# A change to a kernel

A Trainium2 kernel in Tile. Each change is traced through the code before it is run; then its result is given, and at the end why.

## The inputs

From the reference program:

~~~python
D_MODEL = 1024
BATCH = 1
SEQ = 512
DEPTH = 1
CHUNK = 64
QBLK = 128
ATT_HEADS = 16
ATT_HEAD_DIM = 64
ATT_WIDTH = ATT_HEADS * ATT_HEAD_DIM
POOL_WINDOWS = (2, 4, 8, 16)
POOL_GROUPS = len(POOL_WINDOWS)
POOL_WIDTH = D_MODEL
POOL_GROUP_DIM = POOL_WIDTH // POOL_GROUPS
SSM_EXPAND = 2
SSM_INNER = SSM_EXPAND * D_MODEL
SSM_HEAD_DIM = 64
SSM_HEADS = SSM_INNER // SSM_HEAD_DIM
SSM_GROUPS = 4
SSM_HEADS_PER_GROUP = SSM_HEADS // SSM_GROUPS
SSM_STATE = 128
SSM_CONV = 4
SSM_CONV_DIM = SSM_INNER + 2 * SSM_GROUPS * SSM_STATE
N_BRANCHES = 3
N_EXPERTS = 16
N_EXPERT_GROUPS = 4
EXPERTS_PER_GROUP = N_EXPERTS // N_EXPERT_GROUPS
TOP_K = 2
EXPERT_DFF = 512
MOE_BLOCK = 256
DEEPNORM_ALPHA = (2 * DEPTH) ** 0.25
DEEPNORM_BETA = (8 * DEPTH) ** -0.25
LN_EPS = 1e-5
RMS_EPS = 1e-6
IN_SPLITS = (ATT_WIDTH, ATT_WIDTH, ATT_WIDTH, ATT_HEADS, POOL_WIDTH,
             SSM_INNER, SSM_CONV_DIM, SSM_HEADS, N_BRANCHES * D_MODEL)
IN_WIDTH = sum(IN_SPLITS)
~~~

The reference program's inputs, by name, type and shape:

~~~text
x: float32 [1, 512, 1024]
c: float32 [1, 1024]
w_in: float32 [1, 1024, 12336]
b_forget: float32 [1, 16]
w_attn_o: float32 [1, 1024, 1024]
w_pool: float32 [1, 4, 256, 256]
pool_scale: float32 [1, 1024]
conv_w: float32 [1, 4, 3072]
conv_b: float32 [1, 3072]
dt_bias: float32 [1, 32]
a_log: float32 [1, 32]
d_skip: float32 [1, 32]
ssm_norm_w: float32 [1, 2048]
w_ssm_o: float32 [1, 2048, 1024]
w_out: float32 [1, 1024, 1024]
w_ada: float32 [1, 1024, 6144]
b_ada: float32 [1, 6144]
ln_mix_g: float32 [1, 1024]
ln_mix_b: float32 [1, 1024]
ln_ffn_g: float32 [1, 1024]
ln_ffn_b: float32 [1, 1024]
w_router: float32 [1024, 16]
b_router: float32 [16]
w_exp_gate: float32 [1, 16, 1024, 512]
w_exp_up: float32 [1, 16, 1024, 512]
w_exp_down: float32 [1, 16, 512, 1024]
~~~

## The kernel

This version passes the check below. Parts that the changes do not touch are left out, as marked.

~~~python
import math
from contextlib import nullcontext
import concourse.bass as bass
import concourse.tile as tile
from concourse import mybir
from concourse.bass import ds, IndirectOffsetOnAxis
F32 = mybir.dt.float32
F32R = mybir.dt.float32r
BF16 = mybir.dt.bfloat16
I32 = mybir.dt.int32
AF = mybir.ActivationFunctionType
OP = mybir.AluOpType
AX = mybir.AxisListType
PSUM = bass.MemoryType.PSUM
DRAM = bass.MemoryType.DRAM
P = 128
D = 1024
S = 512
NB = S // P
KD = D // P
H = 16
G = 4
E = 16
ST = 3
# ... lines 25 to 27 left out
C_SEL, C_REC, C_KEY, C_G4, C_IE, C_IOB, C_PU, C_SGN, C_TA, C_TB, C_SLOT, C_N = 640, 656, 720, 736, 740, 756, 763, 769, 770, 774, 778, 906
# ... lines 29 to 31 left out
class Net:
    def __init__(self, tc, I, out, dbg=None):
        self.tc, self.nc, self.I, self.out, self.dbg = tc, tc.nc, I, out, dbg or {}
    def dump(self, name, ap, rows=None):
# ... lines 36 to 38 left out
    def pool(self, name, space=None, side="left"):
        if space is None:
            return self.tc.tile_pool(name=name, bufs=1, side=side, reuse_waits="tile")
        return self.tc.tile_pool(name=name, bufs=1, space=space)
    def ht_tiles(self):
        return [self.HT.tile([P, 4, S], F32R, name=f"ht{g}", tag=f"ht{g}", bufs=1) for g in range(4)]
# ... lines 45 to 47 left out
    def mm_tile(self, name="mm"):
        return self.psum.tile([P, 512], F32, name=name, tag="mm", bufs=4)
    def aux_tile(self, name="aux"):
        return self.psum.tile([P, 512], F32, name=name, tag="aux", bufs=4)
    def split(self, hi, lo, src, eng=None):
        self.nc.scalar.copy(hi, src)
        (eng or self.nc.vector).tensor_tensor(lo, src, hi.bitcast(F32), OP.subtract)
    def weights(self, src, n=2048, parts=2):
        w = self.W
        raw = w.tile([P, 2048], F32, name="raw", tag="raw", bufs=self.w_bufs[0])
        hi = w.tile([P, 2048], F32R, name="whi", tag="whi", bufs=self.w_bufs[1])
        lo = w.tile([P, 2048], F32R, name="wlo", tag="wlo", bufs=self.w_bufs[2])
        self.nc.sync.dma_start(raw[:, :n], src)
        st = n // parts
        for i in range(parts):
            s = slice(i * st, (i + 1) * st)
            self.split(hi[:, s], lo[:, s], raw[:, s])
        return hi, lo
    def mm3(self, ps, lh, ll, rh, rl, first, last):
        mm = self.nc.tensor.matmul
        mm(ps, lh, rh, start=first, stop=False)
        mm(ps, lh, rl, start=False, stop=False)
        self.last_mm = mm(ps, ll, rh, start=False, stop=last)
# ... lines 71 to 84 left out
    def proj_t(self, wt, j, ncol=256, nk=8, act=None, k0=0, ps=None, first=True, last=True):
        hi, lo = wt
        if ps is None:
            ps = self.mm_tile()
        for k in range(nk):
            c = slice(k * ncol + j * P, k * ncol + (j + 1) * P)
            a, l = self.hs(k) if act is None else (t[k0 + k] if isinstance(t, list) else t[:, k0 + k] for t in act)
            self.mm3(ps, hi[:, c], lo[:, c], a, l, first and k == 0, last and k == nk - 1)
        return ps
    def proj_n(self, wt, b):
        hi, lo = wt
        ps = self.mm_tile()
        for k in range(KD):
# ... lines 98 to 100 left out
            self.mm3(ps[:, :256], h[:, t], l[:, t], hi[:, c], lo[:, c], k == 0, k == KD - 1)
        return ps
    def transpose(self, out, in_):
        self.nc.tensor.transpose(out, in_, self.ident)
    def build(self):
        with self.pool("const") as self.K, self.pool("psum", PSUM) as self.psum, \
                self.pool("dram", DRAM) as self.dr, self.pool("big") as self.big, self.pool("w") as self.W:
            self.w_bufs = (3, 2, 2)
            self.h_d = self.dr.tile([S, D], F32, name="h_d")
            self.y_d = self.dr.tile([2 * S, D], F32, name="y_d")
# ... lines 111 to 113 left out
            with self.pool("ht") as self.HT:
# ... lines 115 to 120 left out
                self.merged = self.big.tile([P, KD, S], F32, name="merged", tag="b16", bufs=1)
                with self.pool("ssd") as self.T:
                    self.ssd_branch()
                self.C.release()
                with self.pool("pool") as self.T:
                    self.pool_branch()
                with self.pool("att") as self.T:
                    self.att_branch()
                self.F2 = self.tc.alloc_tile_pool(name="fin", bufs=1, side="right", reuse_waits="tile")
                with self.pool("fin2", side="right") as X:
# ... lines 131 to 138 stand in the diff
        nc, K = self.nc, self.K
        c = self.c = K.tile([P, C_N], F32, name="consts")
        s = self.s = K.tile([P, S_N], F32, name="small")
        nc.sync.dma_start(c, self.I["consts"])
        nc.sync.dma_start(s, self.I["small"])
        self.ident = c[:, C_ID:C_ID + P]
        self.tri = c[:, C_TRI:C_TRI + P]
        self.strict = c[:, C_STR:C_STR + P]
        self.mhalf = K.tile([P, NB], F32, name="mhalf")
        nc.vector.memset(self.mhalf, -0.5)
        self.ones = K.tile([P, P], F32, name="ones")
        nc.vector.memset(self.ones, 1.0)
        self.ident_b = K.tile([P, P], BF16, name="ident_b")
        nc.vector.tensor_copy(self.ident_b, self.ident)
        self.mask_b = K.tile([P, P], BF16, name="mask_b")
        nc.vector.tensor_copy(self.mask_b, c[:, C_MASK:C_MASK + P])
        self.ones_b = K.tile([P, P], BF16, name="ones_b")
        nc.vector.tensor_copy(self.ones_b, self.ones)
        self.bef_b = K.tile([P, P], BF16, name="bef_b")
        nc.vector.tensor_copy(self.bef_b, c[:, C_BEF:C_BEF + P])
        self.strict_r = K.tile([P, P], F32R, name="strict_r")
        nc.scalar.copy(self.strict_r, self.strict)
        self.tri4 = K.tile([P, P], F32, name="tri4")
        nc.vector.tensor_scalar(self.tri4, self.tri, 0.25, None, op0=OP.mult)
    def prologue(self):
        nc, T, K, s = self.nc, self.T, self.K, self.s
        self.wfd = self.FD.tile([P, KD * 48], F32, name="wfd")
        nc.sync.dma_start(self.wfd, self.I["wfd"])
        xt = []
        for b in range(NB):
            x = T.tile([P, D], F32, name="x", tag="x", bufs=4)
            nc.sync.dma_start(x, self.I["x"][b * P:(b + 1) * P, :])
            xt.append(x)
        cond = self.cond = K.tile([P, KD], F32, name="cond")
# ... lines 173 to 178 left out
        for b in range(NB):
            for i in range(2):
                nc.vector.bn_stats(st[:, b, i], xt[b][:, i * 512:(i + 1) * 512])
            nc.vector.bn_aggr(mv[:, b], st[:, b])
        rstd = self.rsqrt(T, mv[:, :, 1], NB, 1e-5)
        for b in range(NB):
            nc.vector.tensor_scalar(xt[b], xt[b], mv[:, b, 0:1], rstd[:, b:b + 1], op0=OP.subtract, op1=OP.mult)
        acc = T.tile([P, 2048], F32, name="acc")
        for k in range(KD):
            raw = self.W.tile([P, 2048], F32, name="raw", tag="raw", bufs=self.w_bufs[0])
            nc.sync.dma_start(raw, self.I["wada"][k])
            for h in range(2):
                q = slice(h * 1024, (h + 1) * 1024)
                if k == 0:
                    nc.vector.tensor_scalar(acc[:, q], raw[:, q], cond[:, 0:1], None, op0=OP.mult)
                else:
                    nc.vector.scalar_tensor_tensor(acc[:, q], raw[:, q], cond[:, k:k + 1], acc[:, q],
                                                   op0=OP.mult, op1=OP.add)
        ps = self.mm_tile()
# ... lines 198 to 204 left out
        self.split(self.fh, self.fl, self.wfd)
        for k in range(KD):
            ps = self.aux_tile()
            for b in range(NB):
                self.transpose(ps[:, b * P:(b + 1) * P], xt[b][:, k * P:(k + 1) * P])
            hf = T.tile([P, S], F32, name="hf", tag="hf", bufs=2)
            nc.vector.tensor_scalar(hf, ps, mod[:, 8 + k:9 + k], mod[:, k:k + 1], op0=OP.mult, op1=OP.add)
            self.split(*self.hs(k), hf)
    def decays(self):
        nc, T, K, s = self.nc, self.T, self.K, self.s
        v = nc.vector
        fh, fl = self.fh, self.fl
        ps = self.mm_tile()
        for k in range(KD):
            c = slice(k * 48, (k + 1) * 48)
            self.mm3(ps[:48], fh[:, c], fl[:, c], *self.hs(k), k == 0, k == KD - 1)
        zt = T.tile([48, S], F32, name="zt")
        v.tensor_scalar(zt, ps[:48], s[:48, S_B48:S_B48 + 1], self.c[:48, C_SGN:C_SGN + 1], op0=OP.add, op1=OP.mult)
        pz = self.aux_tile()
        for b in range(NB):
            nc.tensor.transpose(pz[:, b * 48:(b + 1) * 48], zt[:, b * P:(b + 1) * P], self.ident[:48, :48])
# ... lines 226 to 232 left out
        v.tensor_copy(z, pz[:, :n])
# ... lines 234 to 256 left out
        ps = self.aux_tile()
# ... lines 258 to 270 left out
        fr = self.fr = K.tile([P, S], F32R, name="fr", tag="fr", bufs=1)[:64, :]
# ... lines 272 to 278 left out
        nc.scalar.activation(acc, ps, AF.Identity, scale=w(3), bias=s[:, S_CB + cc:S_CB + cc + 1])
# ... lines 280 to 283 left out
    def ssd_proj(self, g):
        nc, T = self.nc, self.T
        xsn = T.tile([P, NB, 512], F32, name="xsn", tag="xsn", bufs=1)
        for u in range(2):
            wt = self.weights(self.I["wu"][5 * g + u])
            for j in range(2):
# ... lines 290 to 293 left out
                pt = self.aux_tile()
# ... lines 295 to 303 left out
        pt = self.aux_tile()
# ... lines 305 to 307 left out
        nc.scalar.activation(bmn, pt, AF.Copy, scale=0.5)
        zs = T.tile([P, NB, 512], F32, name="zs", tag="zs", bufs=1)
# ... lines 310 to 376 left out
    def ssd_end(self, g, yg, ssq):
# ... lines 378 to 383 left out
        yh = T.tile([P, 4, S], F32R, name="yh", tag="yh", bufs=1)
        yl = T.tile([P, 4, S], F32R, name="yl", tag="yl", bufs=1)
        for i in range(4):
            pt = self.aux_tile()
# ... lines 388 to 405 left out
    def gate(self, br, u, bufs=2, tag="gt", pool=None):
# ... lines 407 to 432 left out
    def pool_branch(self):
# ... lines 434 to 436 left out
        raw = T.tile([P, 2048], F32, name="ra", tag="ra", bufs=4)
        nc.sync.dma_start(raw, self.I["wpool"])
        for i in range(2):
            h = slice(i * 1024, (i + 1) * 1024)
            self.split(wp[0][:, h], wp[1][:, h], raw[:, h])
        for g in range(4):
            win = (2, 4, 8, 16)[g]
            wt = self.weights(self.I["wu"][32 + g])
            ph = T.tile([P, 2, S], F32R, name="ph", tag="ph", bufs=1)
            pl = T.tile([P, 2, S], F32R, name="pl", tag="pl", bufs=1)
            for j in range(2):
                ps = self.proj_t(wt, j)
                a = T.tile([P, 16 + S], F32, name="pa", tag="pa", bufs=3)
                u = T.tile([P, S], F32, name="pu", tag="pu", bufs=1)
# ... lines 451 to 454 left out
                while w < win:
                    n = T.tile([P, 16 + S], F32, name="pa", tag="pa", bufs=3)
                    lo = 2 * w - 1
                    v.tensor_tensor(n[:, lo:], a[:, lo:], a[:, lo - w:16 + S - w], OP.add)
# ... lines 459 to 463 left out
                self.split(ph[:, j], pl[:, j], a[:, 16:])
            self.ada_rest(g)
            gt = self.gate(1, g)
            for j in range(2):
                o = g * 2 + j
                ps = self.mm_tile()
                for k in range(2):
                    c = slice(g * 512 + k * 256 + j * P, g * 512 + k * 256 + (j + 1) * P)
                    self.mm3(ps, wp[0][:, c], wp[1][:, c], ph[:, k], pl[:, k], k == 0, k == 1)
                yp = T.tile([P, S], F32, name="yp", tag="yp", bufs=2)
# ... lines 474 to 476 left out
        pt = self.aux_tile()
        self.transpose(pt[:32, :P], self.modc)
        mt = T.tile([32, P], F32, name="mt")
        nc.scalar.copy(mt, pt[:32, :P])
        nc.sync.dma_start(self.m_d, mt)
    def att_branch(self):
# ... lines 483 to 493 left out
        self.seq = 0
        self.loop = False
        with self.pool("attg") as self.T:
            ah = self.T.tile([P, KD, S], F32R, name="ah")
            for k in range(KD):
                nc.scalar.copy(ah[:, k], al[k])
                lo = O.tile([P, S], F32R, name="al", tag="al", bufs=KD + 1)
# ... lines 501 to 506 left out
            for u in range(4):
                if u >= 2:
                    self.out_weights(u - 2)
                wt = self.weights(self.I["wao"][u])
                for j in range(2):
# ... lines 512 to 516 left out
                    for b in range(NB):
                        h, l = hb[b][:, o * P:(o + 1) * P], hb[b][:, D + o * P:D + (o + 1) * P]
# ... lines 519 to 521 left out
    def att_heads(self, out, O, gts):
        nc, T = self.nc, self.T
        v = nc.vector
        vn = T.tile([P, NB, D], F32, name="vn")
        for u in range(4):
            wt = self.weights(self.I["wu"][20 + u])
            for b in range(NB):
                ps = self.proj_n(wt, b)
                nc.scalar.copy(vn[:, b, u * 256:(u + 1) * 256], ps[:, :256])
        half = [slice(0, 64), slice(64, P)]
        k2s = []
        for hh in range(2):
            for i in range(2):
                t = T.tile([P, S], F32R, name=f"k2{hh}{i}")
# ... lines 536 to 541 stand in the diff
        items = [(c, hh, b) for c in range(KD) for hh in range(2) for b in range(NB)]
        ahead = 2
        live = {}
        for i in range(-ahead, len(items) + 1):
            j = i + ahead
            if j < len(items):
                c, hh, b = items[j]
                if hh == 0 and b == 0:
                    fill = self.att_pair(c + 1, pairs) if c + 1 < KD else self.att_gate(O, gts)
                live[j] = self.att_logits(items[j], pairs, live.get(j - 1))
                for _ in range(3):
# ... lines 553 to 559 left out
            if j % 8 == 7:
                for _ in fill:
                    pass
    def att_pair(self, c, pairs):
# ... lines 564 to 566 left out
        wt = self.weights(self.I["wu"][24 + c])
        pqk = []
        for j in range(2):
            ps = self.mm_tile()
            hi, lo = wt
            for k in range(KD):
                cs = slice(k * 256 + j * P, k * 256 + (j + 1) * P)
                self.mm3(ps, hi[:, cs], lo[:, cs], *self.hs(k), k == 0, k == KD - 1)
                yield
            pqk.append(ps)
        pq, pk = pqk
        ops = []
        for hh in range(2):
            a, o = half[hh], half[1 - hh]
            q1 = T.tile([P, S], F32R, name="q1", tag="q1", bufs=4)
            q2 = T.tile([P, S], F32R, name="q2", tag="q2", bufs=3)
            k1 = T.tile([P, S], F32R, name="k1", tag="k1", bufs=4)
# ... lines 584 to 591 left out
            nc.gpsimd.tensor_copy(q2[o], self.c[o, h:h + 1].to_broadcast([64, S]))
            ops.append((q1, k1, q2, k2))
        pairs[c] = ops
    def att_gate(self, O, gts):
        hi, lo = self.weights(self.I["wu"][36])
        for j in range(2):
            ps = self.mm_tile()
            for k in range(KD):
                cs = slice(k * 256 + j * P, k * 256 + (j + 1) * P)
                self.mm3(ps, hi[:, cs], lo[:, cs], *self.hs(k), k == 0, k == KD - 1)
                yield
            t = O.tile([P, S], F32, name="gt", tag="gt", bufs=2)
            self.nc.scalar.activation(t, ps, AF.Tanh, scale=0.5)
            gts.append(t)
    def att_logits(self, item, pairs, prev):
# ... lines 607 to 611 left out
        if b == 0:
# ... lines 613 to 617 left out
            po = self.mm_tile()
# ... lines 619 to 627 left out
        ps = self.aux_tile()
# ... lines 629 to 631 left out
        v.tensor_reduce(mn, ps[:, :n], AX.X, OP.min)
        l = T.tile([P, S], F32, name="l", tag="l", bufs=3)
        nc.scalar.activation(l[:, :n], ps[:, :n], AF.Exp, scale=-1.0, bias=mn, accum_out=rs)
# ... lines 635 to 637 left out
    def att_transpose(self, d):
        c, hh, b = d["item"]
        pt = self.aux_tile()
# ... lines 641 to 644 left out
    def att_values(self, d):
# ... lines 646 to 658 left out
        if g:
# ... lines 660 to 662 left out
            if hh == 0:
                self.att_out.append(self.att_O.tile([P, S], F32, name="al", tag="al", bufs=KD + 1))
            nc.vector.tensor_tensor(self.att_out[c][a], po[a], tmp[a], OP.add)
    def ada_rest(self, part):
# ... lines 667 to 669 left out
        if True:
            acc = self.T.tile([P, D], F32, name="acc2", tag="acc2", bufs=1)
            for kk in range(4):
                raw = self.T.tile([P, 2048], F32, name="ra", tag="ra", bufs=4)
# ... lines 674 to 688 left out
    def mod_row(self, part, pool, name, eng=None):
        t = pool.tile([P, D], F32, name=name, tag=name)
        src = self.m_d[part * 8:(part + 1) * 8, :].rearrange("(o a) b -> o (a b)", o=1)
# ... lines 692 to 697 left out
    def out_weights(self, i):
        raw = self.fetch(self.I["wout"][i])
# ... lines 700 to 705 left out
    def finish(self, X):
        nc, I = self.nc, self.I
        v = nc.vector
        self.X = X
# ... lines 710 to 723 left out
        v.tensor_tensor(w3, w3, self.modc[:, 16:24][:, :, None].to_broadcast([P, KD, E]), OP.mult)
        self.h_out, self.loads = [], []
        x1 = self.x1 = self.big.tile([P, NB, D], F32, name="x1", tag="b16", bufs=1)
        lgp = self.aux_tile("lg")
        R = self.R = self.K.tile([P, NB, E + 7, 4], BF16, name="R")
        for i in range(4):
            o = (C_TA, C_TB)[i // 2]
            src = self.c[:, o:o + NB][:, :, None].to_broadcast([P, NB, E + 7])
            if i % 2:
                nc.gpsimd.tensor_scalar(R[:, :, :, i], src, 2.0, None, op0=OP.mult)
            else:
                nc.gpsimd.tensor_copy(R[:, :, :, i], src)
        self.base = self.K.tile([1, E + 1, 2], BF16, name="base")
        for i in range(2):
            nc.gpsimd.memset(self.base[:, :, i], 4096.0 * (i + 1))
        for b in range(NB):
            nc.sync.dma_start(x1[:, b], I["x"][b * P:(b + 1) * P, :])
        src = []
        for e in range(E - 1):
            src += [(e, u) for u in range(4)]
            if e:
                src += [(e - 1, u) for u in (4, 5)]
        self.src = src + [(E - 1, 0), (E - 1, 1), (E - 2, 4), (E - 2, 5)] + [(E - 1, u) for u in (2, 3, 4, 5)]
        self.raws = [self.next_raw(i) for i in range(5)]
        h = None
        for b in range(NB):
            ps = [self.mm_tile() for _ in range(2)]
            for c, kk in ((0, 0), (1, 0), (0, 1), (1, 1)) if b == 0 else ((0, 0), (0, 1), (1, 0), (1, 1)):
                hi, lo = wt[kk * 2 + c]
                for j in range(4):
                    k = kk * 4 + j
                    kc = slice(j * 512, (j + 1) * 512)
                    hs, ls = slice(k * P, (k + 1) * P), slice(D + k * P, D + (k + 1) * P)
                    self.mm3(ps[c], self.hb[b][:, hs], self.hb[b][:, ls], hi[:, kc], lo[:, kc], k == 0, k == KD - 1)
            with self.tc.high_priority(offset=4000):
                h2, h = h, self.tok_block(X, b, ps, x1[:, b], lmg, lmb)
# ... lines 760 to 764 left out
        self.dump("x1", x1)
        with self.tc.high_priority(offset=4000):
            self.route(X, lgp[:, :NB * E].rearrange("p (b e) -> p b e", b=NB))
    def tok_block(self, X, b, ps, x1, lmg, lmb):
# ... lines 769 to 771 left out
        for c in range(2):
            cs = slice(c * 512, (c + 1) * 512)
            v.scalar_tensor_tensor(x1[:, cs], x1[:, cs], ALPHA, ps[c], op0=OP.mult, op1=OP.add)
            v.bn_stats(st[:, c], x1[:, cs])
# ... lines 776 to 778 left out
        v.scalar_tensor_tensor(x1, x1, mv[:, 0:1], lmg, op0=OP.subtract, op1=OP.mult)
        v.scalar_tensor_tensor(x1, x1, rstd[:, 0:1], lmb, op0=OP.mult, op1=OP.add)
        mv = self.ln_stats(X, x1)
        rstd = self.rsqrt(X, mv[:, 1:2], 1, 1e-5)
        self.mark = self.last_pow
        h = X.tile([P, D], F32, name="h2", tag="h2", bufs=2)
        self.mark1 = v.tensor_scalar(h, x1, mv[:, 0:1], rstd[:, 0:1], op0=OP.subtract, op1=OP.mult)
        return h
    def tok_logits(self, X, b, h, scf, shf, wr, brow, pr):
        nc, v = self.nc, self.nc.vector
        ht = X.tile([P, KD, P], F32, name="h2t", tag="h2t", bufs=1)
        for q in range(2):
            pt = self.aux_tile()
            for k in range(4):
                self.transpose(pt[:, k * P:(k + 1) * P], h[:, (q * 4 + k) * P:(q * 4 + k + 1) * P])
            o = ht[:, q * 4:q * 4 + 4].rearrange("p a b -> p (a b)")
            if q:
                v.tensor_copy(o, pt)
            else:
                nc.scalar.copy(o, pt)
# ... lines 799 to 802 left out
        for i in range(2):
            cs = slice(i * 512, (i + 1) * 512)
            with self.tc.issue_after(self.mark0.ins) if b == NB - 2 and i else nullcontext():
                eng.tensor_tensor(h[:, cs], h[:, cs], scf[:, cs], OP.mult)
                eng.tensor_tensor(h[:, cs], h[:, cs], shf[:, cs], OP.add)
        self.h_out.append(nc.scalar.dma_start(self.h_d[b * P:(b + 1) * P, :], h))
    def moe(self, X):
        nc, I = self.nc, self.I
        v = nc.vector
        self.X = X
# ... lines 813 to 825 stand in the diff
            pj = X.tile([P, NB, 1], F32, name="pjd")
            v.tensor_copy(pj, self.pj[:, :, ds(i, 1)])
            rj = X.tile([P, NB, 4], BF16, name="rjd")
            v.tensor_copy(rj, self.R[:, :, ds(E + i, 1), :].rearrange("p b o c -> p b (o c)"))
            wi = X.tile([P, 6], I32, name="wid")
            v.tensor_copy(wi, self.widx[:, ds(i, 1), :].rearrange("p a u -> p (a u)"))
            ix = X.tile([P, 2], I32, name="ixd")
            ps = self.aux_tile()
# ... lines 834 to 846 stand in the diff
        for i in range(6, 12):
            self.raws.append(self.next_raw(i))
            if i in HB:
                self.after(self.load, self.h_out[HB[i]])
        self.used = self.flip = 0
        self.xt = [X.tile([P, D], F32, name=f"xt{i}") for i in range(2)]
        for t in self.xt:
            nc.gpsimd.memset(t, 0.0)
        self.ix = self.K.tile([P, E + 1, 2], I32, name="ix")
        with self.tc.high_priority(offset=4000):
            mark = self.slots(X, 0, 1)
            g0 = self.gather(0)
            self.slots(X, 1, 2)
            self.gather(1)
# ... lines 861 to 863 left out
        self.raws.append(self.next_raw(12))
# ... lines 865 to 868 left out
        x = self.stage_x(X, self.xt[0])
        for e in range(E - 1):
            self.slots(X, e + 2, e + 3)
            self.gather(e + 2)
            n = self.stage_a(X, x, self.take)
            x = self.stage_x(X, self.xt[(e + 1) % 2])
            if e:
                self.stage_d(X, a, self.ix[:, e - 1, 1:2], self.take)
            a = self.stage_t(X, *n)
            if e == 4:
                with self.tc.issue_after(self.silu.ins):
                    for b in range(NB):
                        nc.scalar.mul(x1[:, b], x1[:, b], ALPHA)
        xs = [x, self.stage_x(X, self.xt[0], self.spare())]
        pg = [self.mm_tile() for _ in range(2)]
        for u in range(2):
            w = self.take()
            for c in range(2):
                self.unit_a(pg[c], xs[c], w, u)
        self.stage_d(X, a, self.ix[:, E - 2, 1:2], self.take)
        w = [self.take() for _ in range(2)]
        pu = [self.mm_tile() for _ in range(2)]
        for c in range(2):
# ... lines 892 to 903 stand in the diff
            src = self.I["we"][e * 6 + u]
        else:
            src = self.we_units[ds(self.perm[e - ST], 1), u].rearrange("a p c -> (a p) c")
        raw = self.fetch(src)
        self.loads.append(self.load)
        if i >= 13:
            self.after(self.load, self.loads[-1 - OUT])
        return raw
    def take(self):
        i = self.used
        self.used += 1
        raw = self.raws[i] if i < len(self.raws) else self.next_raw(i)
        if i == 1:
            with self.tc.issue_after(self.mark.ins), self.tc.issue_after(self.mark1.ins):
                return self.halves(raw, pool=(0,))
        if i in (2, 3):
            with self.tc.issue_after(self.mark.ins):
                return self.halves(raw, pool=(0, 1))
        return self.halves(raw, pool=(1,) if i >= 4 and i % 6 == 5 else ())
    def onehot(self, X, ps, pos, R):
        nc = self.nc
        g = X.tile([P, NB, P], BF16, name="g1", tag="g1", bufs=1)
        for b in range(NB):
            nc.vector.tensor_scalar(g[:, b], self.c[:, C_SLOT:C_SLOT + P], pos[:, b:b + 1], None, op0=OP.is_equal)
            for i in range(2):
                nc.tensor.matmul(ps, g[:, b], R[:, b, 2 * i:2 * i + 2], start=False, stop=b == NB - 1 and i == 1)
    def slots(self, X, a, z):
        nc = self.nc
        ps = self.aux_tile()
# ... lines 933 to 939 left out
        return nc.vector.tensor_copy(self.ix[:, a:z].rearrange("p n c -> p (n c)"), ps[:, :2 * n])
    def fetch_rows(self, xt, it):
        self.got = self.nc.gpsimd.indirect_dma_start(out=xt[:, :], out_offset=None, in_=self.h_d[:, :],
                                                    in_offset=IndirectOffsetOnAxis(ap=it, axis=0),
                                                    bounds_check=S - 1, oob_is_err=False)
        return self.got
# ... lines 946 to 948 left out
    def gather(self, e):
        return self.fetch_rows(self.xt[e % 2], self.ix[:, e, 0:1])
    def stage_x(self, X, xt, room=None):
        if room is None:
            xh, xl = (X.tile([P, KD, P], F32R, name=n, tag=n, bufs=1) for n in ("xh", "xl"))
        else:
            xh, xl = (room[:, i * D:(i + 1) * D].rearrange("p (k q) -> p k q", q=P) for i in range(2))
        for q in range(2):
            pt = self.aux_tile()
            for k in range(4):
                self.transpose(pt[:, k * P:(k + 1) * P], xt[:, (q * 4 + k) * P:(q * 4 + k + 1) * P])
            f = lambda t: t[:, q * 4:q * 4 + 4].rearrange("p a b -> p (a b)")
            self.split(f(xh), f(xl), pt[:, :])
        return xh, xl
    def unit_a(self, ps, x, w, u):
        xh, xl = x
        hi, lo = w
        for k in range(4):
            kc = slice(k * 512, (k + 1) * 512)
            self.mm3(ps, xh[:, u * 4 + k], xl[:, u * 4 + k], hi[:, kc], lo[:, kc],
                     u == 0 and k == 0, u == 1 and k == 3)
    def stage_a(self, X, x, take):
        pg = []
        for m in range(2):
            ps = self.mm_tile()
            for u in range(2):
                self.unit_a(ps, x, take(), u)
            pg.append(ps)
        return pg
    def stage_t(self, X, g, u, room=None):
        nc = self.nc
        a = self.K.tile([P, 512], F32, name="a", tag="fr", bufs=1)
        self.silu = nc.scalar.activation(a, g, AF.Silu)
        nc.vector.tensor_tensor(a, a, u, OP.mult)
        pt = self.aux_tile()
        for k in range(4):
            self.transpose(pt[:, k * P:(k + 1) * P], a[:, k * P:(k + 1) * P])
        if room is None:
            ah, al = (X.tile([P, 4, P], F32R, name=n, tag=n, bufs=1) for n in ("ah2", "al2"))
        else:
            ah, al = (room[:, i * 512:(i + 1) * 512].rearrange("p (k q) -> p k q", q=P) for i in range(2))
# ... lines 990 to 996 stand in the diff
            y = X.tile([P, D], F32, name="yb2", tag="yb2", bufs=1)
        else:
            self.flip ^= 1
            y = (X, self.F)[self.flip].tile([P, D], F32, name="yb", tag=("yb2", "yb")[self.flip], bufs=1)
        for c in range(2):
            hi, lo = take()
            ps = self.mm_tile()
            for k in range(4):
                kc = slice(k * 512, (k + 1) * 512)
                self.mm3(ps, ah[:, k], al[:, k], hi[:, kc], lo[:, kc], k == 0, k == 3)
            cs = slice(c * 512, (c + 1) * 512)
            if last:
                nc.vector.tensor_tensor(y[:, cs], ps, self.gf[:, cs], OP.mult)
# ... lines 1010 to 1015 stand in the diff
    def end(self, X):
        nc, v = self.nc, self.nc.vector
# ... lines 1018 to 1040 stand in the diff
                rstd = self.rsqrt(X, q, 1, 1e-5, scale=1.0 / D)
            if b < NB - 1:
                v.tensor_tensor(m, m, rstd, OP.mult)
                nc.scalar.activation(o, z, AF.Identity, scale=rstd[:, 0:1], bias=m)
                v.tensor_tensor(o, o, lfg, OP.mult)
                for h in (h0, h1):
                    (v if b == 2 else nc.gpsimd).tensor_tensor(o[:, h], o[:, h], lfb[:, h], OP.add)
                nc.sync.dma_start(self.out[b * P:(b + 1) * P, :], o)
            else:
                v.scalar_tensor_tensor(o, z, m, lfg, op0=OP.add, op1=OP.mult)
                for h in (h0, h1):
                    v.scalar_tensor_tensor(o[:, h], o[:, h], rstd[:, 0:1], lfb[:, h], op0=OP.mult, op1=OP.add)
# ... lines 1053 to 1059 stand in the diff
        if i in "0123":
            return self.X.tile([P, 2048], dt, name="raw3", tag=f"raw3{i}", bufs=1)
        elif i == "z":
            return self.X.tile([P, 2048], dt, name="raw4", tag="raw4", bufs=1)
# ... lines 1064 to 1072 stand in the diff
        else:
            self.nc.gpsimd.indirect_dma_start(out=raw[:, :], out_offset=None, in_=self.we_rows,
                                              in_offset=IndirectOffsetOnAxis(ap=gather, axis=0),
                                              bounds_check=E * 768 - 1, oob_is_err=False)
        return raw
    def halves(self, raw, pool=()):
        if self.seq2 % 2:
            hi = self.F.tile([P, 2048], F32R, name="whi2", tag="whi2", bufs=2)
            lo = self.F.tile([P, 2048], F32R, name="wlo2", tag="wlo2", bufs=2)
        else:
            hi = self.W.tile([P, 2048], F32R, name="whi", tag="whi", bufs=self.w_bufs[1])
            lo = self.W.tile([P, 2048], F32R, name="wlo", tag="wlo", bufs=self.w_bufs[2])
        self.seq2 += 1
        for i in range(2):
            sl = slice(i * 1024, (i + 1) * 1024)
            self.split(hi[:, sl], lo[:, sl], raw[:, sl], self.nc.gpsimd if i in pool else self.nc.vector)
        return hi, lo
    def route(self, X, lg):
        nc, c, s, K = self.nc, self.c, self.s, self.K
# ... lines 1092 to 1096 left out
        def bc(ap, k):
            return ap[:, :, None].to_broadcast([P, ap.shape[1], k])
        NG = NB * 4
        mx, sm = T(NB), T(NB)
        pr = self.pr = K.tile([P, NB, E], F32, name="probs")
        v.tensor_reduce(mx, lg, AX.X, OP.max)
        v.tensor_tensor(pr, lg, bc(mx, E), OP.subtract)
        nc.scalar.activation(pr[:, :, :].rearrange("p a b -> p (a b)"), pr[:, :, :].rearrange("p a b -> p (a b)"), AF.Exp)
        v.tensor_reduce(sm, pr, AX.X, OP.add)
        v.reciprocal(sm, sm)
        v.tensor_tensor(pr, pr, bc(sm, E), OP.mult)
        sel = T(NB, E)
        v.tensor_tensor(sel, pr, s[:, S_BR:S_BR + E][:, None, :].to_broadcast([P, NB, E]), OP.add)
        q = sel[:, :, :].rearrange("p b (g j) -> p (b g) j", g=4)
        first = lambda k: c[:, C_G4:C_G4 + 4][:, None, :].to_broadcast([P, k, 4])
        hi, lo, m1, m2, lm = T(NG, 2), T(NG, 2), T(NG, 1), T(NG, 1), T(NG, 1)
        gs, ge, gx, gy = T(NB, 4), T(NB, 4), T(NB), T(NB)
        k0, k1, t, w0, w1 = T(NG, 4), T(NG, 4), T(NG), T(NG, 4), T(NG, 4)
        A = T(NB, E, dt=BF16)
        self.M = [K.tile([P, NB, E], F32, name=f"mask{k}") for k in range(2)]
# ... lines 1117 to 1126 left out
        v.tensor_tensor(w0, k0, first(NG), OP.mult)
        v.tensor_tensor(gs[:, :, :].rearrange("p b (g o) -> p (b g) o", o=1), m1, m2, OP.add)
        v.tensor_reduce(t, w0, AX.X, OP.max)
        v.tensor_reduce(gx, gs, AX.X, OP.max)
        v.tensor_tensor(k0, w0, bc(t, 4), OP.is_equal)
        v.tensor_tensor(ge, gs, bc(gx, 4), OP.is_ge)
        v.scalar_tensor_tensor(w1, k0, -BIG, q, op0=OP.mult, op1=OP.add)
        v.tensor_tensor(ge, ge, first(NB), OP.mult)
        v.tensor_tensor(k1, w1, bc(flat(m2), 4), OP.is_ge)
        v.tensor_reduce(gy, ge, AX.X, OP.max)
        v.tensor_tensor(k1, k1, first(NG), OP.mult)
        v.tensor_tensor(ge, ge, bc(gy, 4), OP.is_equal)
        v.tensor_reduce(t, k1, AX.X, OP.max)
        v.tensor_tensor(m3(self.M[0]), k0, bc(gef, 4), OP.mult)
        v.tensor_tensor(k1, k1, bc(t, 4), OP.is_equal)
        v.tensor_tensor(k0, k0, k1, OP.add)
        v.tensor_tensor(m3(A), k0, bc(gef, 4), OP.mult)
        v.tensor_tensor(m3(self.M[1]), k1, bc(gef, 4), OP.mult)
        Af = A[:, :, :].rearrange("p b e -> p (b e)")
        ps = self.aux_tile()
# ... lines 1147 to 1149 left out
        pt = self.aux_tile()
        for b in range(NB):
            nc.tensor.matmul(pt[:, :E], self.ones_b, A[:, b], start=b == 0, stop=b == NB - 1)
        p1 = self.p1 = K.tile([P, NB, E], F32, name="p1")
        v.tensor_tensor(self.R[:, :, :E, 3], self.R[:, :, :E, 3], self.M[1], OP.add)
        v.scalar_tensor_tensor(p1, ps[:, :NB * E].rearrange("p (b e) -> p b e", b=NB), 1.0, A, op0=OP.add, op1=OP.mult)
        self.cnt = K.tile([P, E], F32, name="cnt")
        nc.scalar.copy(self.cnt, pt[:, :E])
    def weigh(self):
        v, K = self.nc.vector, self.K
        gw = self.gw = K.tile([P, 2 * NB], F32, name="gw")
        t = K.tile([P, NB, E], F32, name="wt")
        sm = K.tile([P, NB], F32, name="ws")
        for k in range(2):
            v.tensor_tensor(t, self.M[k], self.pr, OP.mult)
            v.tensor_reduce(gw[:, k * NB:(k + 1) * NB], t, AX.X, OP.add)
        v.tensor_tensor(sm, gw[:, :NB], gw[:, NB:], OP.add)
        v.reciprocal(sm, sm)
        for k in range(2):
            q = gw[:, k * NB:(k + 1) * NB]
            v.tensor_tensor(q, q, sm, OP.mult)
    def overflow(self):
        c, K = self.c, self.K
# ... lines 1173 to 1175 left out
        room = K.tile([P, 512], F32, name="room", tag="fr", bufs=1)
        def T(*shape):
            a, n[0] = n[0], n[0] + math.prod(shape)
            t = room[:, a:n[0]]
            return t if len(shape) == 1 else t.rearrange("p (a b) -> p a b", b=shape[1])
        def bc(ap, k):
            return ap[:, :, None].to_broadcast([P, ap.shape[1], k])
        def row(off, m, k):
            return c[:, off:off + m][:, None, :].to_broadcast([P, k, m])
# ... lines 1185 to 1191 left out
        v.tensor_reduce(km, key, AX.X, OP.max)
        v.tensor_tensor(star, key, km.to_broadcast([P, E]), OP.is_equal)
# ... lines 1194 to 1205 left out
        v.tensor_tensor(t7, inc[:, None, :].to_broadcast([P, 7, E]), bc(c[:, C_IOB:C_IOB + 7], E), OP.is_le)
        v.tensor_reduce(eob, t7, AX.X, OP.add)
        v.tensor_scalar(eob, eob, float(E - 1), None, op0=OP.min)
        v.tensor_tensor(oh, row(C_IE, E, 7), bc(eob, E), OP.is_equal)
        v.tensor_tensor(t7, oh, exc[:, None, :].to_broadcast([P, 7, E]), OP.mult)
        v.tensor_reduce(s7, t7, AX.X, OP.add)
        v.tensor_tensor(s7, c[:, C_IOB:C_IOB + 7], s7, OP.subtract)
        v.tensor_tensor(t7, oh, star[:, None, :].to_broadcast([P, 7, E]), OP.mult)
        v.tensor_reduce(more, t7, AX.X, OP.add)
        v.tensor_tensor(s7, s7, more, OP.add)
        v.tensor_scalar(s7, s7, 128.0, 128.0, op0=OP.mult, op1=OP.add)
        pj = self.pj = K.tile([P, NB, 7], F32, name="pj")
        mj = T(NB, 7)
        for b in range(NB):
            for src, dst in ((self.p1, pj), (self.M[1], mj)):
                v.tensor_tensor(t7, oh, src[:, b, None, :].to_broadcast([P, 7, E]), OP.mult)
                v.tensor_reduce(dst[:, b], t7, AX.X, OP.add)
        v.tensor_tensor(pj, pj, s7[:, None, :].to_broadcast([P, NB, 7]), OP.subtract)
        v.tensor_tensor(R[:, :, E:, 3], R[:, :, E:, 3], mj, OP.add)
        last = slice(E - 1, E)
        ie = c[:, C_IE:C_IE + E]
        d16 = T(NB, E)
# ... lines 1228 to 1231 left out
        v.tensor_scalar(od[:, last], km, -1.0, float(E), op0=OP.mult, op1=OP.add)
        order = self.order = K.tile([P, E], I32, name="order")
        v.tensor_copy(order, od)
        sb = star[:, None, :].to_broadcast([P, NB, E])
        pp = self.pp = K.tile([P, NB, E], F32, name="pp")
        pe = self.pe = K.tile([P, NB], F32, name="pe")
        sum1 = T(NB, 1)
        for src, dst in ((self.p1, pp), (self.M[1], R[:, :, :E, 3])):
            v.tensor_tensor(d16, src[:, :, last].to_broadcast([P, NB, E]), src, OP.subtract)
            v.tensor_tensor(d16, d16, sb, OP.mult)
            v.tensor_tensor(dst, d16, src if dst is pp else dst, OP.add)
            v.tensor_tensor(d16, src, sb, OP.mult)
            v.tensor_reduce(sum1[:, :, 0], d16, AX.X, OP.add)
            if dst is pp:
                v.tensor_copy(pp[:, :, last], sum1)
# ... lines 1247 to 1252 stand in the diff
        v.tensor_tensor(wf, bc(eob, 6), row(C_PU, 6, 7), OP.add)
        self.widx = K.tile([P, 7, 6], I32, name="widx")
        v.tensor_copy(self.widx, wf)
        self.nob = K.tile([P, 1], I32, name="nob")
        v.tensor_copy(self.nob, inc[:, E - 1:E])
def _layout(inp):
    import numpy as np
    f = lambda a: np.ascontiguousarray(a)
# ... lines 1261 to 1281 left out
    c[:, C_SLOT:C_SLOT + P] = n[None] + 1
# ... lines 1283 to 1299 left out
    rest = wa[:, 2048:].reshape(4, 2, P, 4, D).transpose(3, 0, 2, 1, 4).reshape(16, P, 2048)
    A["wada"] = np.concatenate([first, rest], 0)
    A["rows"] = np.concatenate([g["ln_mix_g"], g["ln_mix_b"], g["ln_ffn_g"], g["ln_ffn_b"]], 0)
# ... lines 1303 to 1308 left out
    for i in range(G):
        us += [unit((x0 + i * 512 + j * 256, 256)) for j in range(2)]
        us.append(unit((x0 + 2048 + i * P, P), (x0 + 2560 + i * P, P)))
# ... lines 1312 to 1330 left out
def build(nc, arrays, dbg=None):
    I = {k: nc.dram_tensor(f"in_{k}_dram", a.shape, F32, kind="ExternalInput").ap() for k, a in arrays.items()}
    out = nc.dram_tensor("out_0_dram", (S, D), F32, kind="ExternalOutput").ap()
    D_ = {k: nc.dram_tensor(k, sh, F32, kind="ExternalOutput").ap() for k, sh in (dbg or {}).items()}
    with tile.TileContext(nc) as tc:
        net = Net(tc, I, out, D_)
        net.we_rows = I["we"].rearrange("a p c -> (a p) c")
        net.we_units = I["we"].rearrange("(e u) p c -> e u p c", u=6)
# ... lines 1339 to 1347 left out
~~~

## The check

Each version is built for the chip and then run in the instruction-level simulator with its race detector on. The run must end, and the outputs must be finite and agree with the reference within bounds. A version can fail by a data race, a semaphore race, a deadlock, NaN or inf, wrong values, a read of memory that it has not written, or a refusal by the build. The simulator fills memory that was never written with NaN and refuses most reads of bytes that still belong to an earlier tile. Tile gives a tile its slot at its first write; tiles of one tag take their slots in the order in which the code first writes them, while other ready work may be reordered; a deadlock over slots is found when the kernel is built. The race detector takes semaphore waits and drains, with what follows from them, as order. Queue order serves between TensorE's matmuls and transposes, except in the row-tile case below; on another engine it does not order a compute instruction's write after an earlier compute instruction's read, whatever the distance. It also counts as data races, when nothing orders them, two engines on one PSUM bank and 32-partition quadrant, reads included; two matmuls from different row tiles of one tiling mode into one bank and quadrant; and two Pool instructions in which different Q7 cores both read or both write the same 16 partitions, the cores being counted from each operand's start partition. A wait on an engine's compute instruction covers its earlier compute instructions. Most reads of SBUF or PSUM bytes last written under another tensor's name are refused, padding included.

## Change 1, to the kernel above

~~~diff
--- before.py
+++ after.py
@@ -131,8 +131,6 @@
                     self.finish(X)
             with self.pool("moe") as X:
                 self.moe(X)
-            with self.pool("end") as X:
-                self.end(X)
             self.F2.release()
             self.F.release()
     def consts(self):
@@ -536,6 +534,10 @@
                 v.tensor_copy(t[half[1 - hh]], self.fr.bitcast(F32))
                 k2s.append(t)
         self.k2s, self.vn, self.att_out, self.att_O = k2s, vn, out, O
+        zero = self.K.tile([P, S], F32, name="zero", tag="fr", bufs=1)
+        nc.gpsimd.memset(zero, 0.0)
+        nc.scalar.dma_start(self.y_d[:, :].rearrange("(p r) (h d) -> p (r h) d", r=2 * S // P, d=S),
+                            zero[:, None, :].to_broadcast([P, 2 * D // P, S]))
         pairs = [None] * KD
         for _ in self.att_pair(0, pairs):
             pass
@@ -813,13 +815,7 @@
         x1 = self.x1
         with self.tc.manual_schedule(engines={mybir.EngineType.SP}):
             self.experts(X)
-        self.rows = self.fetch(None, hold=True)
-        for i in range(2):
-            nc.sync.dma_start(self.rows[:, i * D:(i + 1) * D], I["rows"][2 + i:3 + i, :].to_broadcast([P, D]))
-        dw = self.fetch(None, hold=True)
-        self.dw = dw[:, :2 * NB * P].rearrange("p (i n) -> p i n", i=2 * NB)
-        for i in range(2 * NB):
-            v.tensor_scalar(self.dw[:, i], self.ident, self.gw[:, i:i + 1], None, op0=OP.mult)
+        self.end(X)
         n = nc.values_load(self.nob[0:1, 0:1], min_val=0, max_val=7)
         self.loop = True
         with self.tc.For_i(0, n, 1) as i:
@@ -834,13 +830,16 @@
             nc.tensor.matmul(ps[:, :2], self.ones_b[0:1, :], self.base[:, 0], start=True, stop=False)
             self.onehot(X, ps[:, 0:2], pj[:, :, 0], rj)
             v.tensor_copy(ix, ps[:, :2])
-            self.fetch_rows(self.xt[0], ix[:, 0:1])
+            xt = X.tile([P, D], F32, name="xt0")
+            nc.gpsimd.memset(xt, 0.0)
+            self.fetch_rows(xt, ix[:, 0:1])
             k = [0]
             def take():
                 k[0] += 1
                 return self.halves(self.fetch(None, wi[:, k[0] - 1:k[0]]))
-            a = self.stage_t(X, *self.stage_a(X, self.stage_x(X, self.xt[0]), take))
+            a = self.stage_t(X, *self.stage_a(X, self.stage_x(X, xt), take))
             self.stage_d(X, a, ix[:, 1:2], take, last=True)
+            self.end(X)
     def experts(self, X):
         nc, x1 = self.nc, self.x1
         self.raws.append(self.next_raw(5))
@@ -892,12 +891,32 @@
             for u in range(2):
                 self.unit_a(pu[c], xs[c], w[u], u)
         w = [self.take() for _ in range(2)]
+        self.hold()
         keep = self.spare()
+        self.yx = self.W.tile([P, 2, D], F32R, name="yx", tag="raw", bufs=self.w_bufs[0])
+        self.select(keep[:, D:])
         for c in range(2):
             a = self.stage_t(X, pg[c], pu[c], keep if c else None)
-            self.stage_d(X, a, self.ix[:, E - 1 + c, 1:2], iter(w).__next__, last=c == 1)
+            self.stage_d(X, a, self.ix[:, E - 1:E, 1:2], iter(w).__next__, last=True, out=self.yx if c else None)
     def spare(self):
         return self.slot(F32R)
+    def hold(self):
+        nc, v, I = self.nc, self.nc.vector, self.I
+        self.rows, dw = (self.F2.tile([P, 2048], F32, name="raw2", tag="raw2", bufs=2) for _ in range(2))
+        for i in range(2):
+            nc.sync.dma_start(self.rows[:, i * D:(i + 1) * D], I["rows"][2 + i:3 + i, :].to_broadcast([P, D]))
+        self.dw = dw[:, :2 * NB * P].rearrange("p (i n) -> p i n", i=2 * NB)
+        for i in range(2 * NB):
+            v.tensor_scalar(self.dw[:, i], self.ident, self.gw[:, i:i + 1], None, op0=OP.mult)
+    def select(self, room):
+        g = self.K.tile([P, NB, P], F32, name="sel", tag="fr", bufs=1)
+        pt = self.aux_tile()
+        for b in range(NB):
+            self.nc.vector.tensor_scalar(g[:, b], self.c[:, C_SLOT:C_SLOT + P], self.pe[:, b:b + 1], self.we1[:, b:b + 1],
+                                         op0=OP.is_equal, op1=OP.mult)
+            self.transpose(pt[:, b * P:(b + 1) * P], g[:, b])
+        self.sel = room[:, :S], room[:, S:]
+        self.split(*self.sel, pt)
     def next_raw(self, i):
         e, u = self.src[i]
         if e < ST:
@@ -990,7 +1009,7 @@
         f = lambda t: t[:, :, :].rearrange("p a b -> p (a b)")
         self.split(f(ah), f(al), pt[:, :])
         return ah, al
-    def stage_d(self, X, act, iy, take, last=False):
+    def stage_d(self, X, act, iy, take, last=False, out=None):
         nc = self.nc
         ah, al = act
         if self.loop:
@@ -1010,6 +1029,10 @@
             else:
                 nc.scalar.copy(y[:, cs], ps)
                 nc.gpsimd.tensor_tensor(y[:, cs], y[:, cs], self.gf[:, cs], OP.mult)
+            if out is not None:
+                self.split(out[:, 0, cs], out[:, 1, cs], y[:, cs])
+        if out is not None:
+            return
         with self.tc.issue_after(self.got.ins):
             nc.gpsimd.indirect_dma_start(out=self.y_d[:, :], out_offset=IndirectOffsetOnAxis(ap=iy, axis=0),
                                          in_=y[:, :], in_offset=None, bounds_check=2 * S - 1, oob_is_err=False)
@@ -1018,23 +1041,33 @@
         lfg, lfb = self.rows[:, :D], self.rows[:, D:]
         st = X.tile([P, 4 * NB], F32, name="est")
         gw = self.gw
-        ys = []
-        for b in range(NB):
-            y = X.tile([P, 2, D], F32, name="yk", tag="yk", bufs=NB)
+        yh, yl = self.yx[:, 0], self.yx[:, 1]
+        ys, zs = [], []
+        for b in range(NB):
+            y = (X, X, X, self.W)[b].tile([P, 2, D], F32, name="yk", tag=("raw30", "raw31", "raw33", "raw")[b],
+                                          bufs=(1, 1, 1, self.w_bufs[0])[b])
             nc.sync.dma_start(y, self.y_d[2 * b * P:2 * (b + 1) * P, :].rearrange("(p k) d -> p k d", k=2))
             ys.append(y)
+            zs.append(X.tile([P, D], F32, name="z", tag=("xt0", "xt1", "xh", "xl")[b], bufs=1))
         h0, h1 = slice(0, 512), slice(512, D)
-        for b in range(NB):
-            z, y = self.x1[:, b], ys[b]
+        pz = []
+        for b in range(NB):
+            sh, sl = (t[:, b * P:(b + 1) * P] for t in self.sel)
+            ps = [self.mm_tile(), self.aux_tile()]
+            for p, h in zip(ps, (h0, h1)):
+                self.mm3(p, sh, sl, yh[:, h], yl[:, h], True, h is h1)
+            v.tensor_tensor(zs[b][:, h1], self.x1[:, b, h1], ps[1], OP.add)
+            pz.append(ps[0])
+        for b in range(NB):
+            z, y, ps = zs[b], ys[b], pz[b]
             m, s0, s1, q = (st[:, 4 * b + i:4 * b + i + 1] for i in range(4))
             with self.tc.high_priority(offset=40):
-                ps = self.mm_tile()
                 for k in range(2):
-                    nc.tensor.matmul(ps, self.dw[:, k * NB + b], y[:, k, h0], start=k == 0, stop=k == 1)
+                    nc.tensor.matmul(ps, self.dw[:, k * NB + b], y[:, k, h0], start=False, stop=k == 1)
                 v.scalar_tensor_tensor(z[:, h1], y[:, 0, h1], gw[:, b:b + 1], z[:, h1], op0=OP.mult, op1=OP.add)
                 v.scalar_tensor_tensor(z[:, h1], y[:, 1, h1], gw[:, NB + b:NB + b + 1], z[:, h1], op0=OP.mult, op1=OP.add,
                                        accum_out=s1)
-                v.scalar_tensor_tensor(z[:, h0], ps, 1.0, z[:, h0], op0=OP.mult, op1=OP.add, accum_out=s0)
+                v.scalar_tensor_tensor(z[:, h0], ps, 1.0, self.x1[:, b, h0], op0=OP.mult, op1=OP.add, accum_out=s0)
                 v.tensor_scalar(m, s0, s1, -1.0 / D, op0=OP.add, op1=OP.mult)
                 o = y[:, 0]
                 nc.scalar.activation(y[:, 1], z, AF.Square, bias=m, accum_out=q)
@@ -1053,7 +1086,7 @@
                     nc.sync.dma_start(self.out[b * P:(b + 1) * P, h], o[:, h])
     def slot(self, dt=F32):
         if self.loop:
-            i = "w0"[self.seq % 2]
+            i = "01"[self.seq % 2]
         else:
             i = "wwww"[self.seq] if self.seq < 4 else ("ffwww0123"[self.seq - 4] if self.seq < 13 else "ffzwww0123"[(self.seq - 13) % 10])
         self.seq += 1
@@ -1064,9 +1097,7 @@
         elif i == "w":
             return self.W.tile([P, 2048], dt, name="raw", tag="raw", bufs=self.w_bufs[0])
         return self.F2.tile([P, 2048], dt, name="raw2", tag="raw2", bufs=2)
-    def fetch(self, src, gather=None, hold=False):
-        if hold:
-            return self.F2.tile([P, 2048], F32, name="raw2", tag="raw2", bufs=2)
+    def fetch(self, src, gather=None):
         raw = self.slot()
         if gather is None:
             self.load = self.nc.sync.dma_start(raw, src)
@@ -1247,6 +1278,16 @@
             else:
                 v.tensor_tensor(sum1, sum1, src[:, :, last], OP.subtract)
                 v.tensor_tensor(dst[:, :, last], dst[:, :, last], sum1, OP.add)
+        w1 = self.we1 = K.tile([P, NB], F32, name="we1")
+        for k in range(2):
+            v.tensor_tensor(d16, self.M[k], sb, OP.mult)
+            v.tensor_reduce(sum1[:, :, 0], d16, AX.X, OP.add)
+            gk = self.gw[:, k * NB:(k + 1) * NB]
+            if k:
+                v.tensor_tensor(sum1[:, :, 0], sum1[:, :, 0], gk, OP.mult)
+                v.tensor_tensor(w1, w1, sum1[:, :, 0], OP.add)
+            else:
+                v.tensor_tensor(w1, sum1[:, :, 0], gk, OP.mult)
         v.tensor_scalar(pe, pp[:, :, E - 1], 128.0, None, op0=OP.subtract)
         wf = T(7, 6)
         v.tensor_scalar(eob, eob, 768.0, None, op0=OP.mult)
~~~

### Trace

**1. Hunks in order.**
- `build`: the "end" pool and its `self.end(X)` go.
- `att_heads`: `zero` (K, tag "fr") is memset on Pool, and a DMA from `nc.scalar` fills `y_d`.
- `moe`: the held tiles go; `self.end(X)` runs before the loop and again at the end of its body, which gets its own `xt`.
- `experts`: `hold()`, `yx` (W, tag "raw") and `select` are added; block E stays in `yx` and is not scattered.
- `stage_d`: gains `out`.
- `end`: selection matmuls, `zs` in place of `x1`, and `yk` on tags raw30, raw31, raw33 and raw.
- `slot`: the loop pattern becomes "01"; `fetch` loses `hold`.
- `overflow`: `we1` is added.

**2. Zero fill.** `y_d` is [1024, 1024]. With r = 8 and d = 512 the view is [128, 16, 512]; r steps 1024 and h steps 512, so (r h) is one step. The source is `[P, 2*D//P, S]` = [128, 16, 512]. The shapes agree, only the source repeats, and runs are 2 KiB. Is the "fr" slot free? The last printed read of `self.fr` is the `k2s` copy just above, and `zero` is first written after it. Lines 584-591 and 607-631 are left out. The next printed tile of the tag is `room`, which waits for the DMA's read. Scatters into `y_d` follow the fill through Tile's tile dependencies.

**3. Slot numbers in `experts`.** Four "wwww" slots go first, consistent with raws 0-4 on "ffwww". The 15 trips take 15·4 + 14·2 = 88 units, so the first `spare()` is seq 92: (92-13)%10 = 9, raw33, holding `xs[1]`. Units 88 and 89 at seq 93, 94 are f, f. Units 90 and 91 are z, w; 92 and 93 are w, w; 94 and 95 at seq 99, 100 are raw30, raw31. `keep` at seq 101 is raw32. Thus `yk` on raw30, raw31 and raw33 avoids `keep`, which must survive because `self.sel` lives in it.

**4. `hold`.** Two raw2 tiles with `bufs=2`: the earlier occupants are units 88 and 89, whose `halves` reads precede `hold()` in the code. No later printed allocation uses raw2, since the loop pattern has no "f". SP has its manual order, but all weight DMAs have been issued by then, so the rows DMA waiting for unit 88 blocks nothing that unit 88 needs. `dw` writes 1024 columns and only those are read.

**5. Tag "raw" in W.** The order is 91, 92, 93, then `yx`, then `yk[3]`, then the loop's `yk[3]`. With three slots, `yx` replaces 91 and `yk[3]` replaces 92; the loop's takes 93's slot. `yx` stays live, needing only one slot beside the rotating one. No cycle appears.

**6. `select`.** `g` is 4·128 = 512 columns on "fr", after the previous `a`, and the next `a` waits for its transposes. `sel` occupies `keep[:, 1024:1536]` and `[1536:2048]`, while `stage_t` with `room=keep` writes columns 0-1023. They are disjoint. `hi` and `lo` are F32R written by ScalarE copy and VectorE subtract, one PSUM input each. PSUM then holds `pg` and `pu` on four mm banks, and `pt` on aux.

**7. Algebra of the selection.** `g[token, slot] = (slot+1 == pe)·we1`. C_SLOT holds n+1 and `pe` is the star's position minus 128, as the hidden `slots` presumably uses it for block E. The transpose gives [slot, token], so `lhsT.T @ y` yields token rows. `we1` sums `M[k]·star·gw[k]` over the two choices, the weight that `dw` would have applied. The `y_d` row of such a token is zero, so it is counted once. Unused slots of `yx` hold finite rows: `xt` was memset and then gathered into, so zero times finite adds nothing.

**8. Is `self.gw` there at `overflow()`?** `overflow` now reads `self.gw`, and `weigh` creates it. Both calls are in left-out lines (861-863 or 865-868 are candidates). If `weigh` came second, the build would raise an attribute error. The printed lines do not decide this; `weigh` is defined directly before `overflow`, and it needs only `M` and `pr` from `route`.

**9. `iy` for block E-1.** `self.ix[:, E - 1:E, 1:2]` is [P, 1, 1], where other calls give [P, 1]. It names the same 128 integers, with partitions in dim 0 and unit dims after. Whether the builder objects to the extra unit dim is not printed; the addressed bytes are right. For c = 1, `iy` is unused because `stage_d` returns before the scatter.

**10. `end`, PSUM.** For b = 0..3 each trip takes one mm and one aux bank: four and four. The aux group has start on its first matmul and stop on its third, then VectorE adds it into `zs[b][:, h1]`. The mm group starts with three F32R matmuls and continues with two F32 ones, `start=False`. The Trainium skill's PSUM page says the first matmul's flag clears its own bank's bits and later ones accumulate there; each group has its own bank, so none clears another's. The extra priority cannot pass the write dependency on that bank.

**11. `end`, SBUF.** `zs` uses xt0, xt1, xh, xl, 4 KiB each, equal to their earlier tiles. xt1 was last read for `xs[0]`, xt0 for `xs[1]`. In `zs[b]`, h1 is written by the first loop, h0 by the `scalar_tensor_tensor` with `self.x1[:, b, h0]`, and both precede `Square`. `x1` is not overwritten, so a second `end` starts from the same data. `lfg`, `lfb`, `dw`, `sel` and `yx` all remain live.

**12. Loop body.** The six fetches alternate raw30, raw31, starting at seq 102 (even, raw30); `yk` follows them. The old `self.xt[0]` has lost its slot to a `z`, but the body now allocates its own `xt`, memsets it and gathers into it. Out-of-bounds rows are zero, so no NaN. `stage_d` scatters into `y_d` before the reload.

**13. `out` written twice.** The first `end` stores all 512 rows, and a loop trip stores them again. If `n` is 0 there is one store. If not, the order rests on Tile's handling of `self.out` and of loop entry; each back edge is a drain and full barrier. The repeated store needs overflow beyond the star's second block to matter.

**14. Weighing.** No certain fault was found. The possible ones are the `gw` order and the 3-D offset (both build refusals), then the repeated `out` store. The riskiest new access is `end`'s read of `sel` and `yx` after `yk` has taken neighbouring slots; it is closed by `("raw30", "raw31", "raw33", "raw")`, which leaves raw32 alone, and by the three "raw" slots. The forecast is a pass.

Verdict before the run: it passes the check (chance of passing: 72 in 100).

### Result

The version passed the check.

## Why change 1 passed

A near version deadlocked:

~~~text
DeadlockException: Deadlock detected!
Tile z_11694 (needed by I-11712, InstTensorTensor from kernel.py::1057) is waiting for a slot of tag 'xt0' of pool 'moe' (bufs=1); all of that tag's slots are held by xt0_8476.
If the tiles on a line above must be live at the same time, raise bufs= for their tag or give some of them another tag.
  line 1384, in kernel: build(nc, arrays)
  line 1374, in build: with tile.TileContext(nc) as tc:
~~~

From that version to this one:

~~~diff
--- before.py
+++ after.py
@@ -831,10 +831,12 @@
             self.onehot(X, ps[:, 0:2], pj[:, :, 0], rj)
             v.tensor_copy(ix, ps[:, :2])
-            self.fetch_rows(self.xt[0], ix[:, 0:1])
+            xt = X.tile([P, D], F32, name="xt0")
+            nc.gpsimd.memset(xt, 0.0)
+            self.fetch_rows(xt, ix[:, 0:1])
             k = [0]
             def take():
                 k[0] += 1
                 return self.halves(self.fetch(None, wi[:, k[0] - 1:k[0]]))
-            a = self.stage_t(X, *self.stage_a(X, self.stage_x(X, self.xt[0]), take))
+            a = self.stage_t(X, *self.stage_a(X, self.stage_x(X, xt), take))
             self.stage_d(X, a, ix[:, 1:2], take, last=True)
             self.end(X)
~~~

The deciding place is the reuse of `self.xt[0]`'s slot. The code now calls `end` in two places: once before the `For_i` loop and once at the end of its body. Its first `z` takes tag "xt0", which has one slot. That slot is free only after every access to the tile holding it, including accesses that the code writes later.

In the near version the loop body still had `self.fetch_rows(self.xt[0], ix[:, 0:1])` and `self.stage_x(X, self.xt[0])`. Those uses stand after the first `end`, so `xt0_8476` could not be released before `z_11694` needed the slot. Yet the code places that `z` first. The message names this wait: tag 'xt0', `bufs=1`, held by `xt0_8476`.

Here `xt = X.tile([P, D], F32, name="xt0")` makes a new tile in the body. The last use of the old one is then `self.stage_x(X, self.xt[0], self.spare())` in `experts`, ahead of `end`. `nc.gpsimd.memset(xt, 0.0)` also gives rows that the bounded gather skips a value under the new name.

The rule comes from the message and the account of Tile under "The check": a tile gets its slot at its first write, in code order within a tag. The earlier kernel was protected because `z` was `self.x1[:, b]` and `end` came after the loop, in a pool of its own.

On a chip. No chip run of this version is shown, and a pass in the simulator leaves that open.

The trace in hindsight. Step 12 decided it: "the body now allocates its own xt, memsets it and gathers into it". It treats this as a question of lost data, though, and does not see that a later use of the old tile would have blocked `z`. Step 14 then put the greatest risk on `sel` and `yx`, which the near run does not support.

The recounts agree: 60 + 28 = 88 units, `spare()` at 92 on raw33, `keep` at 101 on raw32, loop start at 102 on raw30.

Steps 2, 7 and 8 rest partly on left-out lines. The build settles the doubts of steps 8 and 9: `self.gw` exists in time, and the [P, 1, 1] offset is accepted. For step 13, nothing printed shows how many loop trips ran, so the repeated store may not have run.

To carry over. When a change gives a tile the one-slot tag of an earlier tile, search all later code, loop bodies included, for uses of that earlier tile. One use written after the new tile's first write can make the build deadlock: it does so when that use cannot be reordered ahead of the write, as in the near version's loop body, which comes behind the first `end`.
